# Hybrid layer: gated linear recurrence, sparse attention, gated output projection, layer norm

A Trainium2 kernel in Tile, and a series of changes to it. Each change is traced through the code, then its result is given.

The kernel projects 512 tokens through many 128-column weight tiles on TensorE, with each operand split into a high and a low float32r half and three matmuls per product. While those projections are traced, `_Weave` interleaves generator chains: `hgrn` runs the chunked linear recurrence, `cmp_kv` and `cmp_scores` the compressed attention, and `attn_scores`, `soften` and `values` the two causal key branches. `soften` transposes probabilities in 32x32 blocks into one `BIG` tile, DMAs move them into one `TURN` tile with keys on partitions, and `values` accumulates them in `pso` pairs. `weave.tick()` fixes the order in which chain code is traced, matmuls, DMAs and some marked instructions are kept in that order, and pool slots with Tile's dependencies order the rest. After the branch projections, the output matmul, the residual and the layer norm finish each 128-token tile.

## The kernel

This version passes the check below.

~~~python
from contextlib import ExitStack
import numpy as np
import concourse.bass as bass
import concourse.tile as tile
from concourse import mybir
from concourse._compat import with_exitstack
F32 = mybir.dt.float32
F32R = mybir.dt.float32r
I32 = mybir.dt.int32
AF = mybir.ActivationFunctionType
ALU = mybir.AluOpType
AX = mybir.AxisListType
S = 512
DM = 1024
P = 128
KT = DM // P
NEG = -1.0e30
ALPHA = 2.0 ** 0.25
EPS = 1e-5
AHEAD = 1
FIRST = 2.0 ** -64
C_Q, C_KV, C_G, C_ZA, C_QB, C_F, C_I, C_ZB, C_GA, C_GB = (
    0, 512, 1280, 1304, 1816, 2328, 2840, 3352, 3864, 4888)
C_END = 5912
_COLS = {"kcmp": C_KV, "vcmp": C_KV + 128, "kslc": C_KV + 256, "v0": C_KV + 384,
         "kwin": C_KV + 512, "v1": C_KV + 640}
for _n, _c, _k in (("qb", C_QB, 4), ("q", C_Q, 4), ("zb", C_ZB, 4), ("za", C_ZA, 4),
                   ("ga", C_GA, 8), ("gb", C_GB, 8)):
    _COLS.update({"%s%d" % (_n, _i): _c + 128 * _i for _i in range(_k)})
SEQ = "kslc q0 kwin q1 v q2 q3 kcmp vcmp zb0 zb1 zb2 zb3 za0 za1 za2 za3".split()
M_TILES = ("qb0 qb1 qb2 qb3 " + " ".join(SEQ).replace(" v ", " v0 v1 ") + " "
           "ga0 gb0 ga1 gb1 ga2 gb2 ga3 gb3 ga4 gb4 ga5 gb5 ga6 gb6 ga7 gb7").split()
M_INDEX = {n: i for i, n in enumerate(M_TILES)}
NB = 4 + len(M_TILES)
NV, PV = 256 + 24, 320
BRANCH = [("b", 0), ("b", 2), ("b", 4), ("a", 0), ("a", 2), ("b", 6), ("a", 4), ("a", 6)]
def _columns(name):
    c = np.arange(_COLS[name], _COLS[name] + 128)
    if name[0] == "q" and name[1] != "b" or name[:2] == "za":
        c = _COLS[name[:-1] + "0"] + 64 * int(name[-1]) + np.r_[0:64, 256:320]
    return c
O_LB = NB
O_NG = O_LB + 8
O_PEK = O_NG + 4
O_PEV = O_PEK + 16
O_END = O_PEV + 16
K_ID, K_TRI, K_CM, K_RV, K_SM, K_COS, K_SIN, K_MASK, K_END = (
    0, 128, 256, 384, 388, 900, 1412, 1924, 2436)
D = dict(h0=8, h2=4, h3=6, h4=2, h5=8, h6=4, n0=3, n1=2, n2=9, c0=1, c1=6, c2=7, c3=7, r0=5, p0=4, p1=9, p2=1,
         s0=10, s2=0, s3=1, v0=10, v1=10, v2=9, v3=11, e0=4, e1=3, t0=2, t1=4, t2=3, t3=1, t4=2, a5=1)
class _Weave:
    def __init__(self):
        self.now, self.runs, self.late, self.held = 0, [], [], 0
    def start(self, chain, delay=0):
        self.runs.append([chain, self.now + delay])
    def tick(self):
        for run in list(self.runs):
            if run[1] <= self.now:
                wait = next(run[0], None)
                if wait is None:
                    self.runs.remove(run)
                else:
                    run[1] = self.now + wait
        for work in self.late:
            work()
        self.late.clear()
        self.now += 1
    def claim(self, ticks):
        while self.now < self.held:
            yield 1
        self.held = self.now + ticks
    def drain(self):
        while self.runs:
            self.tick()
@with_exitstack
def layer_kernel(ctx: ExitStack, tc: tile.TileContext, xT, xn, w0, wi, wf, wv, small, brow, consts,
                 w1, w2, wbr, wout, lng, lnb, out):
    nc = tc.nc
    V, A, G = nc.vector, nc.scalar, nc.gpsimd
    class T:
        @staticmethod
        def matmul(*a, **k):
            return tc.keep_in_program_order(nc.tensor.matmul(*a, **k))
        @staticmethod
        def transpose(*a, **k):
            return tc.keep_in_program_order(nc.tensor.transpose(*a, **k))
    def dma(o, i):
        tc.keep_in_program_order(nc.sync.dma_start(o, i))
    cst = ctx.enter_context(tc.tile_pool(name="cst", bufs=1))
    strm = ctx.enter_context(tc.tile_pool(name="strm", bufs=3))
    t2 = ctx.enter_context(tc.tile_pool(name="t2", bufs=57))
    t4 = ctx.enter_context(tc.tile_pool(name="t4", bufs=3))
    big = ctx.enter_context(tc.tile_pool(name="big", bufs=1))
    turn = ctx.enter_context(tc.tile_pool(name="turn", bufs=1))
    sm = ctx.enter_context(tc.tile_pool(name="sm", bufs=8))
    pa = ctx.enter_context(tc.tile_pool(name="pa", bufs=2, space=bass.MemoryType.PSUM))
    pss = ctx.enter_context(tc.tile_pool(name="pss", bufs=2, space=bass.MemoryType.PSUM))
    pst = ctx.enter_context(tc.tile_pool(name="pst", bufs=2, space=bass.MemoryType.PSUM))
    pso = ctx.enter_context(tc.tile_pool(name="pso", bufs=2, space=bass.MemoryType.PSUM))
    def T2(n=512, dt=F32):
        return t2.tile([P, n], dt, name="t2", tag="t2")
    def T4():
        return t4.tile([P, 1024], F32R, name="t4", tag="t4")
    def BIG():
        return big.tile([P, 4096], F32, name="big", tag="big")
    def TURN():
        return turn.tile([P, 4096], F32R, name="turn", tag="turn")
    def SM(n, name):
        return sm.tile([P, n], F32, name="sm_" + name, tag="sm")
    def PA():
        return pa.tile([P, 512], F32, name="pa", tag="pa")
    def PS():
        return pss.tile([P, 512], F32, name="pss", tag="pss")
    def PT():
        return pst.tile([P, 512], F32, name="pst", tag="pst")
    def PO():
        return pso.tile([P, 512], F32, name="pso", tag="pso")
    def dma_act(o, i):
        tc.keep_in_program_order(A.dma_start(o, i))
    def act_set(name):
        return tc.keep_in_program_order(A.preload_act_table_set(name)).ins
    def split2(src, dst_hi, dst_lo):
        A.copy(dst_hi, src)
        V.tensor_tensor(dst_lo, src, dst_hi.bitcast(F32), ALU.subtract)
    first = T2(), T2()
    halves = slice(0, 256), slice(256, 512)
    for n in halves:
        dma(first[0][:, n], xT[:, 0, n])
        dma_act(first[1][:, n], w0[0][:, n])
    act_set("sigmoid_and_others")
    zero = T2(128)
    V.memset(zero, 0.0)
    warm = PO()
    for _ in range(7):
        T.matmul(warm[:, 0:128], zero, zero, start=True, stop=True)
    sml = cst.tile([P, O_END], F32, name="sml")
    con = cst.tile([P, K_SM], F32, name="con")
    xh, xl = [], []
    fps = [PO(), PO(), PS(), PS()]
    for kt in range(KT):
        xr, wr = first if kt == 0 else (T2(), T2())
        if kt:
            dma(xr, xT[:, kt])
            dma(wr, w0[kt])
        if kt == 4:
            dma(sml, small)
        h, l, wh, wl = T2(dt=F32R), T2(dt=F32R), T2(dt=F32R), T2(dt=F32R)
        xh.append(h)
        xl.append(l)
        if kt == 0:
            for n in halves:
                A.copy(h[:, n], xr[:, n])
                tc.keep_in_program_order(V.tensor_copy(wh[:, n], wr[:, n]))
                tc.keep_in_program_order(V.tensor_tensor(l[:, n], xr[:, n], h[:, n].bitcast(F32), ALU.subtract))
                tc.keep_in_program_order(V.tensor_tensor(wl[:, n], wr[:, n], wh[:, n].bitcast(F32), ALU.subtract))
            for i, j in ((0, 0), (1, 0), (0, 1), (1, 1)):
                for a, b in ((wh, h), (wh, l), (wl, h)):
                    for m in (2 * j, 2 * j + 1):
                        T.matmul(fps[m][:, halves[i]], a[:, 128 * m:128 * m + 128], b[:, halves[i]],
                                 start=i == 0 and a is wh and b is h, stop=False)
            continue
        A.copy(h, xr)
        V.tensor_copy(wh, wr)
        V.tensor_tensor(l, xr, h.bitcast(F32), ALU.subtract)
        V.tensor_tensor(wl, wr, wh.bitcast(F32), ALU.subtract)
        for a, b in ((wh, h), (wh, l), (wl, h)):
            for m in range(4):
                T.matmul(fps[m], a[:, 128 * m:128 * m + 128], b, start=False,
                         stop=kt == KT - 1 and a is wl)
    order = M_TILES + ["br%s%d" % b for b in BRANCH]
    raws, parts = {}, {}
    def load(i):
        if i < len(order) and i not in raws:
            raws[i] = strm.tile([P, 1024], F32, name="wraw", tag="wraw")
            dma(raws[i], wf[i] if i < len(M_TILES) else wbr[i - len(M_TILES)])
    def split(i):
        if i < len(order) and i not in parts:
            hi = strm.tile([P, 1024], F32R, name="whi", tag="whi")
            lo = strm.tile([P, 1024], F32R, name="wlo", tag="wlo")
            split2(raws[i], hi, lo)
            parts[i] = hi, lo
    for i in range(3):
        load(i)
    smask, cosT, sinT, amask = [T2() for _ in range(4)]
    dma(con, consts[:, 0:K_SM])
    for i, t in enumerate((smask, cosT, sinT, amask)):
        dma(t, consts[:, K_SM + 512 * i:K_SM + 512 * i + 512])
    ident = con[:, K_ID:K_ID + 128]
    tri = con[:, K_TRI:K_TRI + 128].bitcast(I32)
    cmask = con[:, K_CM:K_CM + 128].rearrange("p (i n) -> p i n", n=32)
    rvalid = con[:, K_RV:K_RV + 4]
    def bias(m):
        return sml[:, m:m + 1]
    ones = cst.tile([P, 32], F32, name="ones")
    G.memset(ones, 1.0 / 128.0)
    hbias = cst.tile([P, NB], F32, name="hbias")
    epst = cst.tile([P, 1], F32, name="epst")
    G.memset(epst, EPS)
    V.tensor_scalar(hbias, sml[:, 0:NB], 0.5, None, ALU.mult)
    attn_sb = [T2() for _ in range(4)]
    for t in attn_sb:
        G.memset(t, 0.0)
    kcB = cst.tile([P, 32], F32, name="kcB")
    vv = cst.tile([P, 4, 2, 256], F32R, name="vv")
    asum = cst.tile([P, 4, 512], F32, name="asum")
    vcB = cst.tile([P, 128], F32, name="vcB")
    split(0)
    sig_f = []
    for m in range(4):
        s = T2()
        A.activation(s, fps[m], AF.Sigmoid, bias=bias(m))
        sig_f.append(s)
    split(1)
    weave = _Weave()
    def proj(name):
        i = M_INDEX[name]
        load(i + 3)
        split(i + 2)
        hi, lo = parts[i]
        ps = PA()
        for kt in range(KT):
            if kt % 2 == 0:
                weave.tick()
            c = slice(128 * kt, 128 * kt + 128)
            T.matmul(ps, hi[:, c], xh[kt], start=kt == 0, stop=False)
            T.matmul(ps, hi[:, c], xl[kt], start=False, stop=False)
            T.matmul(ps, lo[:, c], xh[kt], start=False, stop=kt == KT - 1)
        return ps, 4 + i
    def proj_i(tt):
        c = slice(128 * tt, 128 * tt + 128)
        ps = PA()
        for kt in range(KT):
            if kt % 2 == 0:
                weave.tick()
            T.matmul(ps, xh[kt][:, c], wis[kt][0], start=kt == 0, stop=False)
            T.matmul(ps, xh[kt][:, c], wis[kt][1], start=False, stop=False)
            T.matmul(ps, xl[kt][:, c], wis[kt][0], start=False, stop=kt == KT - 1)
        v = T2()
        tc.keep_in_program_order(V.tensor_tensor(v, ps, bri, ALU.add))
        vi.append(v)
    vtail = []
    def split_vtail():
        for k in range(2):
            raw, hi, lo = T2(NV), T2(NV, F32R), T2(NV, F32R)
            dma(raw, wv[k])
            split2(raw, hi, lo)
            vtail.append((hi, lo))
    def proj_v():
        i = M_INDEX["v0"]
        load(i + 3)
        split(i + 2)
        load(i + 4)
        for tt in range(4):
            c = slice(128 * tt, 128 * tt + 128)
            ps = PA()
            for kt in range(KT):
                if kt % 4 == 0:
                    weave.tick()
                if kt < 6:
                    n = slice(PV * (kt % 3), PV * (kt % 3) + NV)
                    hi, lo = (t[:, n] for t in parts[i + kt // 3])
                else:
                    hi, lo = vtail[kt - 6]
                T.matmul(ps[:, 0:NV], xh[kt][:, c], hi, start=kt == 0, stop=False)
                T.matmul(ps[:, 0:NV], xh[kt][:, c], lo, start=False, stop=False)
                T.matmul(ps[:, 0:NV], xl[kt][:, c], hi, start=False, stop=kt == KT - 1)
            v = T2(NV)
            tc.keep_in_program_order(V.tensor_tensor(v, ps[:, 0:NV], brv, ALU.add))
            vd = vv[:, tt].rearrange("p b (g c) -> p b g c", c=64)
            v4 = v[:, 0:256].rearrange("p (b g c) -> p b g c", b=2, c=64)
            split2(v4, vd[:, :, 0:4:3], vd[:, :, 1:3])
            G.tensor_copy(gat[:, tt], v[:, 256:NV])
            vts.append(vv[:, tt])
        gates()
        split(i + 3)
    def silu_tile(name):
        ps, m = proj(name)
        s, dst = T2(), T2()
        A.activation(s, ps, AF.Sigmoid, bias=bias(m))
        V.scalar_tensor_tensor(dst, ps, bias(m), s, ALU.add, ALU.mult)
        return dst
    def evac(name):
        ps, m = proj(name)
        r = T2()
        A.activation(r, ps, AF.Identity, bias=bias(m))
        return r
    def chunks(ap):
        return ap.rearrange("p (t c s) -> p t c s", c=2, s=64)
    def transpose4(src, n=4):
        ps = PT()
        for j in range(n):
            T.transpose(ps[:, 128 * j:128 * j + 128], src[:, 128 * j:128 * j + 128], ident)
        return ps
    lbt = cst.tile([P, 8], F32, name="lbt")
    lb, oml = lbt[:, 0:4], lbt[:, 4:8]
    def lower_bounds():
        l0, l1 = sml[:, O_LB:O_LB + 4], sml[:, O_LB + 4:O_LB + 8]
        lmx, lex = SM(4, "lmx"), SM(8, "lex")
        V.tensor_tensor(lmx, l0, l1, ALU.max)
        V.tensor_tensor(lex[:, 0:4], l0, lmx, ALU.subtract)
        V.tensor_tensor(lex[:, 4:8], l1, lmx, ALU.subtract)
        A.activation(lex, lex, AF.Exp)
        V.tensor_tensor(lmx, lex[:, 0:4], lex[:, 4:8], ALU.add)
        V.reciprocal(lmx, lmx)
        V.tensor_tensor(lb, lex[:, 0:4], lmx, ALU.mult)
        V.tensor_scalar(oml, lb, -1.0, 1.0, ALU.mult, ALU.add)
    ob = [None] * 4
    klf, osq, exps, zs = {}, {}, [], {}
    ngh = cst.tile([P, 4], F32, name="ngh")
    V.tensor_scalar(ngh, sml[:, O_NG:O_NG + 4], 0.5, None, ALU.mult)
    def hgrn(h):
        k, lf = klf[h]
        b = T2()
        V.tensor_tensor_scan(b, smask, lf, 0.0, ALU.mult, ALU.add)
        bc, qc = chunks(b), chunks(qs[h])
        bl = bc[:, :, :, 63]
        cm = SM(16, "cm").rearrange("p (w t c) -> p w t c", w=2, c=2)
        V.memset(cm[:, 0, :, 1], 0.0)
        V.tensor_copy(cm[:, 0, :, 0], bl[:, :, 0])
        V.tensor_tensor(cm[:, 1, :, 0], bl[:, :, 0], bl[:, :, 1], ALU.add)
        V.tensor_copy(cm[:, 1, :, 1], bl[:, :, 1])
        eb, e1, e2 = T2(), T2(), T2()
        for w, e in ((1, e2), (0, e1)):
            V.tensor_tensor(chunks(e), cm[:, w].unsqueeze(3).to_broadcast([P, 4, 2, 64]), bc, ALU.subtract)
        yield D["h2"]
        qp = T2()
        qpc = chunks(qp)
        A.activation(e2, e2, AF.Exp)
        A.activation(qpc[:, :, 0], chunks(e1)[:, :, 0], AF.Exp, scale=-1.0)
        A.activation(e1, e1, AF.Exp)
        A.activation(eb, b, AF.Exp)
        dlab = SM(4, "dlab")
        A.activation(dlab, cm[:, 1, :, 0], AF.Exp)
        V.tensor_tensor(e2, e2, k, ALU.mult)
        yield D["h3"]
        V.tensor_tensor(e1, e1, k, ALU.mult)
        qeM = T2()
        ebc, qmc = chunks(eb), chunks(qeM)
        V.tensor_tensor(qpc[:, :, 1], qc[:, :, 1], ebc[:, :, 1], ALU.mult)
        V.scalar_tensor_tensor(qpc[:, :, 0], qc[:, :, 0], FIRST, qpc[:, :, 0], ALU.mult, ALU.mult)
        V.scalar_tensor_tensor(qmc[:, :, 0], qc[:, :, 0], FIRST, ebc[:, :, 0], ALU.mult, ALU.mult)
        V.tensor_tensor(qmc[:, :, 1], qpc[:, :, 1], ebc[:, :, 0, 63:64].to_broadcast([P, 4, 64]), ALU.mult)
        yield D["h4"]
        kMT = T2()
        ps = transpose4(e2, 3)
        A.copy(kMT[:, 0:384], ps[:, 0:384])
        pst_ = PS()
        for t in range(4):
            c = slice(128 * t, 128 * t + 128)
            T.matmul(pst_[:, c], e1[:, c], qp[:, c], start=True, stop=True)
        at = attn_sb[h]
        V.copy_predicated(at.rearrange("p (t s) -> p t s", s=128), tri.unsqueeze(1).to_broadcast([P, 4, 128]),
                          pst_.rearrange("p (t s) -> p t s", s=128))
        yield D["h5"]
        while len(vi) < 4:
            yield 1
        vt = [vi[t][:, 128 * h:128 * h + 128] for t in range(4)]
        pu = PS()
        for t in range(3):
            c = slice(128 * t, 128 * t + 128)
            T.matmul(pu[:, c], kMT[:, c], vt[t], start=True, stop=True)
        st = T2()
        V.tensor_copy(st[:, 0:128], pu[:, 0:128])
        for t in (1, 2):
            c = slice(128 * t, 128 * t + 128)
            V.scalar_tensor_tensor(st[:, c], st[:, 128 * t - 128:128 * t], dlab[:, t:t + 1], pu[:, c],
                                   ALU.mult, ALU.add)
        yield D["h6"]
        po = PO()
        for t in range(4):
            c = slice(128 * t, 128 * t + 128)
            T.matmul(po[:, c], vt[t], at[:, c], start=t == 0, stop=False)
        for t in range(1, 4):
            c = slice(128 * t, 128 * t + 128)
            T.matmul(po[:, c], st[:, 128 * t - 128:128 * t], qeM[:, c], start=False, stop=t == 3)
        o, sq = T2(), T2()
        A.activation(chunks(o)[:, :, 0], chunks(po)[:, :, 0], AF.Identity, scale=1.0 / FIRST)
        A.copy(chunks(o)[:, :, 1], chunks(po)[:, :, 1])
        A.activation(sq, o, AF.Square)
        osq[h] = o, sq
    def hgrn_norm():
        while len(osq) < 4:
            yield 1
        yield D["n0"]
        pm = PS()
        for h in range(4):
            T.matmul(pm[32 * h:32 * h + 32], ones, osq[h][1], start=True, stop=True)
        rs = T2()
        V.tensor_scalar(rs, pm, EPS, None, ALU.add)
        yield D["n1"]
        nat = act_set("natural_log_exp_and_others")
        with tc.issue_after(nat):
            A.activation(rs, rs, AF.Ln)
            A.activation(rs, rs, AF.Exp, scale=-0.5)
        exps.append(act_set("exp_and_others"))
        rms = []
        for h in range(4):
            rms.append(T2())
            for b in range(4):
                dma(rms[h][32 * b:32 * b + 32], rs[32 * h:32 * h + 32])
            yield 3
        yield D["n2"] - 9
        for h in range(4):
            while "zb%d" % h not in zs:
                yield 1
            o = osq[h][0]
            G.tensor_tensor(o, o, rms[h], ALU.mult)
            yield 2
            V.scalar_tensor_tensor(o, o, ngh[:, h:h + 1], zs["zb%d" % h], ALU.mult, ALU.mult)
            ob[h] = T2(dt=F32R), T2(dt=F32R)
            split2(o, *ob[h])
            yield 1
    def cmp_hidden(a, de):
        tt = T2()
        for g in range(2):
            for r in range(2):
                dma(tt[64 * r:64 * r + 64, 256 * g:256 * g + 256],
                            de[64 * g:64 * g + 64, 256 * r:256 * r + 256])
        mv = [T2(), T2()]
        mvv = [t.rearrange("p (j g n) -> p j g n", j=8, g=2) for t in mv]
        for t in mvv:
            G.memset(t[:, :, :, 31], 0.0)
        yield D["c0"]
        pe = sml[:, (O_PEK, O_PEV)[a]:(O_PEK, O_PEV)[a] + 16]
        ttv = tt.rearrange("p (g n e) -> p g n e", g=2, e=8)
        for jh in range(2):
            V.tensor_tensor(mvv[jh][:, :, :, 0:31], ttv[:, :, jh:jh + 31].rearrange("p g n e -> p e g n"),
                            pe[:, 8 * jh:8 * jh + 8].unsqueeze(2).unsqueeze(3).to_broadcast([P, 8, 2, 31]),
                            ALU.add)
        mvs[a] = mv
    mvs, ready = [None, None], set()
    def cmp_kv():
        yield D["c1"]
        while None in mvs:
            yield 1
        yield from weave.claim(5)
        hp = PS()
        for j in range(16):
            for a in range(2):
                T.matmul(hp[64 * a:64 * a + 64, 0:128], mvs[a][j // 8][:, 64 * (j % 8):64 * (j % 8) + 64],
                         w1s[a][j // 4][:, 128 * (j % 4):128 * (j % 4) + 128], start=j == 0, stop=j == 15)
            if j == 7:
                yield 1
        he, hs = T2(128), T2(128)
        A.activation(he, hp[:, 0:128], AF.Exp, scale=-1.0)
        V.tensor_scalar(he, he, 1.0, None, ALU.add)
        V.reciprocal(he, he)
        V.tensor_tensor(hs, hp[:, 0:128], he, ALU.mult)
        yield D["c2"]
        yield from weave.claim(2)
        ps = PT()
        T.transpose(ps[:, 0:128], hs, ident)
        hT = T2()
        V.tensor_copy(hT[:, 0:64], ps[:, 0:64])
        V.tensor_copy(hT[:, 64:320].rearrange("p (g r n) -> p g r n", g=2, r=4),
                      ps[:, 64:128].rearrange("p (g n) -> p g n", g=2).unsqueeze(2).to_broadcast([P, 2, 4, 32]))
        yield D["c3"]
        yield from weave.claim(2)
        ps = PT()
        T.matmul(ps[:, 0:64], w2s[:, 0:128], hT[:, 0:64], start=True, stop=False)
        for g in range(2):
            T.matmul(ps[:, 64 + 64 * g:128 + 64 * g], hT[:, 64 + 128 * g:192 + 128 * g], w2s[:, 128:192],
                     start=False, stop=g == 1)
        for g in range(2):
            V.tensor_copy(kcB[64 * g:64 * g + 64], ps[64 * g:64 * g + 64, 32 * g:32 * g + 32])
        A.copy(vcB, ps[:, 64:192])
        ready.add("cmp")
    gat = cst.tile([P, 4, 24], F32, name="gat")
    gv = gat.rearrange("p i (h b) -> p i h b", b=3)
    def gates():
        gflat = gat.rearrange("p i c -> p (i c)")
        A.activation(gflat, gflat, AF.Exp, scale=-1.0)
        V.tensor_scalar(gflat, gflat, 1.0, 2.0, ALU.add, ALU.mult)
        V.reciprocal(gflat, gflat)
        V.tensor_tensor(gv[:, :, :, 0], gv[:, :, :, 0], rvalid.unsqueeze(2).to_broadcast([P, 4, 8]), ALU.mult)
        ready.add("gates")
    def rope(raw):
        rot, r = T2(), T2()
        for b in range(4):
            dma(rot[32 * b:32 * b + 32], raw[32 * (b ^ 1):32 * (b ^ 1) + 32])
        V.tensor_tensor(r, raw, cosT, ALU.mult)
        return r, rot
    KH = cst.tile([P, 2, 512], F32R, name="kh")
    KL = cst.tile([P, 2, 512], F32R, name="kl")
    def keys(br, raw):
        r, rot = rope(raw)
        yield D["r0"]
        V.tensor_tensor(rot, rot, sinT, ALU.mult)
        V.tensor_tensor(r, r, rot, ALU.add)
        split2(r, KH[:, br], KL[:, br])
        ready.add("keys%d" % br)
    QAB = {}
    def queries(m, q):
        r, rot = rope(q)
        yield D["r0"]
        V.tensor_tensor(rot, rot, sinT, ALU.mult)
        V.tensor_tensor(r, r, rot, ALU.add)
        QAB[m] = T2(dt=F32R), T2(dt=F32R)
        split2(r, *QAB[m])
    PTc = {}
    def cmp_scores():
        while "cmp" not in ready or len(qraw) < 4:
            yield 1
        yield from weave.claim(2)
        pg = PS(), PS()
        for m in range(4):
            for g in range(2):
                gs = slice(64 * g, 64 * g + 64)
                T.matmul(pg[g][32 * m:32 * m + 32], kcB[gs], qraw[m][gs], start=True, stop=True)
        sT = T2(), T2()
        A.copy(sT[0], pg[0])
        V.tensor_copy(sT[1], pg[1])
        yield D["p2"]
        for g in range(2):
            weave.start(cmp_probs(g, sT[g]), 2 * g)
    def cmp_probs(g, src):
        yield from weave.claim(2)
        ps = transpose4(src)
        s = T2()
        s3 = s.rearrange("p (x n) -> p x n", n=32)
        V.tensor_tensor(s.rearrange("p (i m n) -> p i m n", i=4, n=32),
                        ps.rearrange("p (i m n) -> p i m n", i=4, n=32),
                        cmask.unsqueeze(2).to_broadcast([P, 4, 4, 32]), ALU.add)
        mx = SM(16, "mx")
        V.tensor_reduce(mx, s3, AX.X, ALU.max)
        V.tensor_tensor(s3, s3, mx.unsqueeze(2).to_broadcast([P, 16, 32]), ALU.subtract)
        A.activation(s, s, AF.Exp, scale=0.125)
        yield D["p0"]
        while "gates" not in ready:
            yield 1
        V.tensor_reduce(mx, s3, AX.X, ALU.add)
        V.reciprocal(mx, mx)
        mxm = mx.rearrange("p (i m) -> p i m", i=4)
        V.tensor_tensor(mxm, mxm, gv[:, :, 4 * g:4 * g + 4, 0], ALU.mult)
        V.tensor_tensor(s3, s3, mx.unsqueeze(2).to_broadcast([P, 16, 32]), ALU.mult)
        yield D["p1"]
        yield from weave.claim(2)
        ps = transpose4(s)
        PTc[g] = T2()
        A.copy(PTc[g], ps)
    units = [(i, brs) for i in range(3, -1, -1) for brs in (((0,), (1,)) if i >= 2 else ((0, 1),))]
    turned, spent, finished, accs = [0], [0], [0], {}
    blocks = []
    def attn_scores():
        blocks.append(BIG())
        for u, (i, brs) in enumerate(units):
            n, nb = 128 * (i + 1), len(brs)
            for ms in ((0, 1, 2, 3),) if i == 0 else ((0, 1), (2, 3)):
                while not {"keys%d" % b for b in brs} <= ready or not set(ms) <= set(QAB):
                    yield 1
                yield from weave.claim(D["e0"])
                nm = len(ms)
                mn, den, ts = SM(2 * nm * nb, "mn"), SM(2 * nm * nb, "dn"), {}
                dsts = {}
                for z, m in enumerate(ms):
                    if i or z % 2 == 0:
                        pg = (PS(), PS()) if z < nm // 2 else (PT(), PT())
                    qh, ql = (t[:, 128 * i:128 * i + 128] for t in QAB[m])
                    for s, (q, k) in enumerate(((qh, KH), (qh, KL), (ql, KH))):
                        for ab in range(2):
                            r = slice(64 * ab, 64 * ab + 64)
                            d = dsts[m, ab] = pg[ab][:, 256 * (z % 2) * (i == 0):][:, 0:nb * n]
                            if nb == 1:
                                kk = k[r, brs[0], 0:n]
                            else:
                                d, kk = d.rearrange("p (b k) -> p b k", b=2), k[r, :, 0:n]
                            T.matmul(d, q[r], kk, start=s == 0, stop=s == 2)
                def masked(ms=ms, dsts=dsts, mn=mn, den=den, ts=ts, n=n, nb=nb):
                    for z, m in enumerate(ms):
                        for ab in range(2):
                            p = ts[m, ab] = T2()
                            for x in range(nb):
                                c, h = slice(n * x, n * x + n), (ab * len(ms) + z) * nb + x
                                V.tensor_tensor_reduce(out=p[:, c], in0=dsts[m, ab][:, c], in1=amask[:, 512 - n:512],
                                                       op0=ALU.add, op1=ALU.min, scale=-0.125, scalar=3.0e38,
                                                       accum_out=mn[:, h:h + 1])
                                A.activation(p[:, c], p[:, c], AF.Exp, bias=mn[:, h:h + 1], scale=-1.0,
                                             accum_out=den[:, h:h + 1])
                weave.late.append(masked)
                weave.start(soften(u, ms, ts, den), D["e1"])
                yield D["v%d" % i]
    def soften(u, ms, ts, den):
        i, brs = units[u]
        n, nb, nm = 128 * (i + 1), len(brs), len(ms)
        while "gates" not in ready:
            yield 1
        V.reciprocal(den, den)
        den4 = den.rearrange("p (g m b) -> p g m b", g=2, m=nm)
        gate = gv[:, i, :, 1 + brs[0]:1 + brs[0] + nb].rearrange("p (g m) b -> p g m b", g=2)
        V.tensor_tensor(den4, den4, gate[:, :, ms[0]:ms[0] + nm], ALU.mult)
        for ab in range(2):
            for z, m in enumerate(ms):
                for x in range(nb):
                    c, h = slice(n * x, n * x + n), (ab * nm + z) * nb + x
                    if z % 2:
                        A.mul(ts[m, ab][:, c], ts[m, ab][:, c], den[:, h:h + 1])
                    else:
                        V.tensor_scalar(ts[m, ab][:, c], ts[m, ab][:, c], den[:, h:h + 1], None, ALU.mult)
        yield D["t0"]
        while turned[0] < u:
            yield 1
        nst = nb * (i + 1)
        view = blocks[0].rearrange("p (c h s) -> p c h s", h=8, s=32)
        for ab in range(2):
            for m in ms:
                V.transpose(view[:, 0:4 * nst, 4 * ab + m], ts[m, ab][:, 0:128 * nst].rearrange("p (c s) -> p c s", s=32))
        if ms[-1] == 3:
            yield D["t3"]
            while spent[0] < u:
                yield 1
            w = TURN()
            to = w.bitcast(F32)[:, 0:1024 * nst].rearrange("p (c a x) -> p c a x", a=4, x=256)
            of = blocks[0][:, 0:1024 * nst].rearrange("p (c b x) -> p c b x", b=4, x=256)
            for a in range(4):
                for b in range(4):
                    dma(to[32 * b:32 * b + 32, :, a], of[32 * a:32 * a + 32, :, b])
            turned[0] = u + 1
            yield D["t1"]
            for st in range(nst):
                weave.start(values(u, st, w[:, 1024 * st:1024 * st + 1024]), D["t4"] * st)
    def values(u, st, wf):
        i, brs = units[u]
        br, j = brs[st // (i + 1)], st % (i + 1)
        hi = T4()
        split2(wf.bitcast(F32), hi, wf)
        yield D["t2"]
        if (br, j) == (0, 0):
            accs[i] = PO(), PO()
        for ab in range(2):
            for k, t in enumerate((hi, wf)):
                T.matmul(accs[i][ab], vts[j][:, br, 128 * ab:128 * ab + 128],
                         t.rearrange("p (a g x) -> p a g x", a=4, g=2)[:, :, ab],
                         start=(br, j) == (0, 0) and k == 0, stop=(br, j) == (1, i) and k == 1)
        if st == (i + 1) * len(brs) - 1:
            spent[0] += 1
        if (br, j) == (1, i):
            acc, o = accs[i], T2()
            for ab in range(2):
                own, other = slice(64 * ab, 64 * ab + 64), slice(64 - 64 * ab, 128 - 64 * ab)
                A.copy(o[own], acc[ab][other])
                s, t = (x.rearrange("p (a m s) -> p a m s", a=4, m=4) for x in (o, acc[ab]))
                dst = asum[own, :, 128 * i:128 * i + 128].rearrange("p m (a s) -> p a m s", a=4)
                if "sum" in ready:
                    V.tensor_tensor(o[own], o[own], acc[ab][own], ALU.add)
                    V.tensor_tensor(dst, dst, s[own], ALU.add)
                else:
                    V.tensor_tensor(dst, s[own], t[own], ALU.add)
            finished[0] += 1
    def attn_sum():
        while len(PTc) < 2:
            yield 1
        yield from weave.claim(3)
        pc = [PO(), PO(), PT(), PT()]
        for g in range(2):
            for m in range(4):
                rows = slice(32 * m, 32 * m + 32)
                T.matmul(pc[m][64 * g:64 * g + 64], vcB[rows, 64 * g:64 * g + 64], PTc[g][rows],
                         start=True, stop=True)
        for m in (2, 3, 0, 1):
            c = 512 - 128 * finished[0]
            if c:
                (A.copy, V.tensor_copy)[m % 2](asum[:, m, 0:c], pc[m][:, 0:c])
            if c < 512:
                V.tensor_tensor(asum[:, m, c:512], asum[:, m, c:512], pc[m][:, c:512], ALU.add)
        ready.add("sum")
        while finished[0] < 4:
            yield 1
        yield D["a5"]
        for m in range(4):
            while "za%d" % m not in zs:
                yield 1
            r = asum[:, m]
            V.tensor_tensor(r, r, zs["za%d" % m], ALU.mult)
            oa[m] = T2(dt=F32R), T2(dt=F32R)
            split2(r, *oa[m])
            yield 1
    oa = [None] * 4
    vi, vts, wis = [], [], []
    bri, brv = T2(), T2(NV)
    dma(bri, brow[:, 0:512].to_broadcast([P, 512]))
    dma(brv, brow[:, 512:512 + NV].to_broadcast([P, NV]))
    qs = []
    wish = TURN()
    for m in range(4):
        his = wish[:, 1024 * m:1024 * m + 1024]
        for kt in (2 * m, 2 * m + 1):
            raw, hi, lo = T2(), his[:, 512 * (kt % 2):512 * (kt % 2) + 512], T2(dt=F32R)
            dma(raw, wi[kt])
            split2(raw, hi, lo)
            wis.append((hi, lo))
        qs.append(silu_tile("qb%d" % m))
    w2s = T2(192)
    w1b = BIG()
    w1s = [[w1b[:, 2048 * a + 512 * j:2048 * a + 512 * j + 512] for j in range(4)] for a in range(2)]
    dma(w2s, w2)
    for a in range(2):
        for j in range(4):
            dma(w1s[a][j], w1[a, :, 512 * j:512 * j + 512])
    nat = act_set("natural_log_exp_and_others")
    with tc.issue_after(nat):
        lower_bounds()
        for h in range(4):
            k, lf = T2(), T2()
            fg = sig_f[h]
            V.tensor_scalar(fg, fg, oml[:, h:h + 1], lb[:, h:h + 1], ALU.mult, ALU.add)
            V.tensor_scalar(k, fg, -1.0, 1.0, ALU.mult, ALU.add)
            A.activation(lf, fg, AF.Ln)
            klf[h] = k, lf
    exps.append(act_set("exp_and_others"))
    def cmp_tile(a, name):
        ps, m = proj(name)
        de = T2()
        A.activation(de.rearrange("p (r u) -> p r u", r=2), ps.rearrange("p (u r) -> p r u", r=2),
                     AF.Identity, bias=bias(m))
        weave.start(cmp_hidden(a, de))
    qraw = []
    def q_tile(m):
        qraw.append(evac("q%d" % m))
        weave.start(queries(m, qraw[m]))
    for t in range(4):
        weave.start(hgrn(t), D["h0"])
        proj_i(t)
    for name in SEQ:
        if name[1:] == "cmp":
            cmp_tile("kv".index(name[0]), name)
            if name[0] == "v":
                weave.start(cmp_kv())
            continue
        if name[0] == "k":
            weave.start(keys(int(name == "kwin"), evac(name)))
            continue
        if name[0] == "q":
            m = int(name[1])
            if m == 0:
                split_vtail()
            q_tile(m)
            if m == 1:
                weave.start(hgrn_norm(), D["s2"])
            if m == 3:
                weave.start(cmp_scores(), D["s3"])
                weave.start(attn_sum())
            continue
        if name == "v":
            weave.start(attn_scores(), D["s0"])
            proj_v()
            continue
        ps, m = proj(name)
        z, t = T2(), T2()
        A.activation(z, ps, AF.Identity, bias=bias(m))
        with tc.issue_after(exps[-1]):
            A.activation(t, ps, AF.Tanh, bias=hbias[:, m:m + 1], scale=0.5)
        V.scalar_tensor_tensor(z, t, 1.0, z, ALU.add, ALU.mult)
        zs[name] = z
    wo, woraw = [], {}
    def load_out(kt):
        if 0 <= kt < 8:
            woraw[kt] = [T2(), T2()]
            for hf in range(2):
                dma(woraw[kt][hf], wout[kt, :, 512 * hf:512 * hf + 512])
    def minus_mean(src, scale=1.0):
        s = SM(2, "rsum")
        for hf in range(2):
            A.activation(src[hf], src[hf], AF.Identity, scale=scale, accum_out=s[:, hf:hf + 1])
        nm = SM(1, "nm")
        V.tensor_scalar(nm, s[:, 0:1], s[:, 1:2], -1.0 / DM, ALU.add, ALU.mult)
        return nm
    wmean = {}
    def mean_out(kt):
        wmean[kt] = minus_mean(woraw[kt])
    def split_out(kt):
        hl = [(T2(dt=F32R), T2(dt=F32R)) for _ in range(2)]
        nm = wmean[kt]
        for raw, (hi, lo) in zip(woraw[kt], hl):
            A.activation(hi, raw, AF.Identity, bias=nm)
            V.scalar_tensor_tensor(lo, raw, nm, hi.bitcast(F32), ALU.add, ALU.subtract)
        wo.append(hl)
    def out_ahead(n):
        n += AHEAD
        load_out(n + 2)
        if 0 <= n < 8:
            split_out(n)
        if 0 <= n + 1 < 8:
            mean_out(n + 1)
    gm = {}
    for i in range(8):
        for c in "ab":
            name = "g%s%d" % (c, i)
            ps, m = proj(name)
            gm[name] = T2()
            with tc.issue_after(exps[-1]):
                A.activation(gm[name], ps, AF.Tanh, bias=hbias[:, m:m + 1], scale=0.5)
            out_ahead(2 * i + "ab".index(c) - 16)
    y, rb = [], {}
    lg, lbn = [T2(), T2()], [T2(), T2()]
    for n, (mix, m0) in enumerate(BRANCH):
        i = len(M_TILES) + n
        load(i + 3)
        split(i + 2)
        hi, lo = parts[i]
        if mix == "a" and m0 == 0:
            weave.drain()
        for m in (m0, m0 + 1):
            ps = (PA, PS)[m % 2]()
            for kt in range(4):
                if kt % 2 == 0:
                    weave.tick()
                o4 = (oa if mix == "a" else ob)[kt]
                c = slice(512 * (m - m0) + 128 * kt, 512 * (m - m0) + 128 * kt + 128)
                T.matmul(ps, hi[:, c], o4[0], start=kt == 0, stop=False)
                T.matmul(ps, hi[:, c], o4[1], start=False, stop=False)
                T.matmul(ps, lo[:, c], o4[0], start=False, stop=kt == 3)
            r = T2()
            V.scalar_tensor_tensor(r, gm["g%s%d" % (mix, m)], 1.0, ps, ALU.add, ALU.mult)
            if mix == "b":
                rb[m] = r
            else:
                V.tensor_tensor(r, r, rb[m], ALU.add)
                hl = T2(dt=F32R), T2(dt=F32R)
                split2(r, *hl)
                y.append(hl)
        out_ahead(n)
    for hf in range(2):
        n = slice(512 * hf, 512 * hf + 512)
        dma(lg[hf], lng[:, n].to_broadcast([P, 512]))
        dma(lbn[hf], lnb[:, n].to_broadcast([P, 512]))
    nat = act_set("sqrt_and_others")
    resb = BIG()
    res = [[resb[:, 1024 * tt + 512 * hf:1024 * tt + 512 * hf + 512] for hf in range(2)] for tt in range(4)]
    for tt in range(4):
        for hf in range(2):
            dma(res[tt][hf], xn[128 * tt:128 * tt + 128, 512 * hf:512 * hf + 512])
        nm = minus_mean(res[tt], ALPHA)
        for hf in range(2):
            A.activation(res[tt][hf], res[tt][hf], AF.Identity, bias=nm)
    eye, r2h, r2l = T2(128, F32R), T2(256, F32R), T2(256, F32R)
    rlast = res[3][1][:, 256:512]
    V.tensor_copy(eye, ident)
    A.activation(r2h, rlast, AF.Identity, scale=2.0)
    V.scalar_tensor_tensor(r2l, rlast, 2.0, r2h.bitcast(F32), ALU.mult, ALU.subtract)
    def outputs(ps, tt, hf, a, b):
        c = slice(128 * tt, 128 * tt + 128)
        for kt in range(8):
            hi, lo = wo[kt][hf]
            T.matmul(ps, y[kt][0][:, c], hi[:, a:b], start=kt == 0, stop=False)
            T.matmul(ps, y[kt][0][:, c], lo[:, a:b], start=False, stop=False)
            T.matmul(ps, y[kt][1][:, c], hi[:, a:b], start=False, stop=kt == 7)
            yield kt
    for tt in range(3):
        bst = SM(12, "bst")
        xr = res[tt]
        bank = (PT, PO, PA)[tt]
        pso_ = bank(), bank()
        runs = [outputs(pso_[hf], tt, hf, 0, 512) for hf in range(2)]
        if tt == 0:
            for _ in zip(*runs):
                pass
        for hf in range(2):
            for _ in runs[hf]:
                pass
            V.scalar_tensor_tensor(xr[hf], pso_[hf], 0.5, xr[hf], ALU.mult, ALU.add)
            V.bn_stats(bst[:, 6 * hf:6 * hf + 6], xr[hf])
            V.tensor_tensor(xr[hf], xr[hf], lg[hf], ALU.mult)
        ag = SM(2, "ag")
        V.bn_aggr(ag, bst[:, 0:12])
        rs = SM(1, "rs")
        with tc.issue_after(nat):
            A.activation(rs, ag[:, 1:2], AF.Sqrt, bias=epst)
        V.reciprocal(rs, rs)
        for hf in range(2):
            V.scalar_tensor_tensor(xr[hf], xr[hf], rs[:, 0:1], lbn[hf], ALU.mult, ALU.add)
            dma(out[128 * tt:128 * tt + 128, 512 * hf:512 * hf + 512], xr[hf])
    xr, ss, junk = res[3], SM(4, "ss"), T2()
    for u, (hf, a, b) in enumerate(((0, 0, 512), (1, 0, 256))):
        ps = PS()[:, 0:b - a]
        for _ in outputs(ps, 3, hf, a, b):
            pass
        V.scalar_tensor_tensor(xr[hf][:, a:b], ps, 0.5, xr[hf][:, a:b], ALU.mult, ALU.add)
        A.activation(junk[:, 0:b - a], xr[hf][:, a:b], AF.Square, accum_out=ss[:, u:u + 1])
        V.tensor_tensor(xr[hf][:, a:b], xr[hf][:, a:b], lg[hf][:, a:b], ALU.mult)
    V.tensor_scalar(ss[:, 0:1], ss[:, 0:1], 1.0 / DM, EPS, ALU.mult, ALU.add)
    V.scalar_tensor_tensor(ss[:, 1:2], ss[:, 1:2], 1.0 / DM, ss[:, 0:1], ALU.mult, ALU.add)
    ps = PT()[:, 0:256]
    run = outputs(ps, 3, 1, 256, 512)
    next(run)
    T.matmul(ps, eye, r2h, start=False, stop=False)
    T.matmul(ps, eye, r2l, start=False, stop=False)
    for _ in run:
        pass
    with tc.issue_after(nat):
        A.activation(junk[:, 0:256], ps, AF.Square, scale=0.5, accum_out=ss[:, 2:3])
        A.activation(ss[:, 3:4], ss[:, 2:3], AF.Sqrt, scale=1.0 / DM, bias=ss[:, 1:2])
    V.scalar_tensor_tensor(rlast, ps, 0.5, lg[1][:, 256:512], ALU.mult, ALU.mult)
    V.reciprocal(ss[:, 3:4], ss[:, 3:4])
    for hf, a, b, store in ((0, 0, 512, dma), (1, 0, 256, dma_act), (1, 256, 512, dma)):
        V.scalar_tensor_tensor(xr[hf][:, a:b], xr[hf][:, a:b], ss[:, 3:4], lbn[hf][:, a:b], ALU.mult, ALU.add)
        store(out[384:512, 512 * hf + a:512 * hf + b], xr[hf][:, a:b])
def _constants():
    c = np.zeros((128, K_END), np.float32)
    p = np.arange(128)
    c[:, K_ID:K_ID + 128] = np.eye(128)
    c[:, K_TRI:K_TRI + 128] = p[:, None] <= p[None, :]
    n = np.arange(32)
    for i in range(4):
        t = 128 * i + p
        c[:, K_CM + 32 * i:K_CM + 32 * i + 32] = np.where(
            (16 * n[None, :] + 31 <= t[:, None]) & (n[None, :] < 31), 0.0, NEG)
        c[:, K_RV + i] = t >= 31
    c[:, K_SM:K_SM + 512] = np.arange(512) % 64 != 0
    inv = (np.float32(10000.0) ** (-np.arange(0, 64, 2, dtype=np.float32) / np.float32(64))).astype(np.float32)
    ang = np.arange(512, dtype=np.float32)[None, :] * inv[p % 32][:, None]
    c[:, K_COS:K_COS + 512] = np.cos(ang)
    c[:, K_SIN:K_SIN + 512] = np.sin(ang) * np.where(p % 64 < 32, -1.0, 1.0)[:, None]
    c[:, K_MASK + 384:K_MASK + 512] = np.where(p[None, :] <= p[:, None], 0.0, NEG)
    return c
def kernel(**inputs):
    import concourse.bacc as _bacc
    from concourse.bass_utils import run_bass_kernel_spmd as _run
    a = {k: np.asarray(v) for k, v in inputs.items()}
    x, w, b = a["x"][0], a["w_in"][0], a["b_in"][0]
    f32 = np.float32
    xT = np.ascontiguousarray(x.T.reshape(8, 128, 512).transpose(1, 0, 2))
    w0 = np.ascontiguousarray(w[:, C_F:C_F + 512].reshape(8, 128, 512))
    wi = np.ascontiguousarray(w[:, C_I:C_I + 512].reshape(8, 128, 512))
    wf = np.zeros((len(M_TILES), 128, 8, 128), f32)
    small = np.zeros((128, O_END), f32)
    for m in range(4):
        small[:, m] = b[C_F + 128 * m:C_F + 128 * m + 128]
    for m, name in enumerate(M_TILES):
        c = _columns(name)
        wf[m] = w[:, c].reshape(8, 128, 128).transpose(1, 0, 2)
        small[:, 4 + m] = b[c]
    cv = np.r_[C_KV + 384:C_KV + 512, C_KV + 640:C_KV + 768, C_G:C_G + 24]
    wv = w[:, cv].reshape(8, 128, NV)
    for j in range(2):
        t = wf[M_INDEX["v%d" % j]].reshape(128, 1024)
        for k in range(3):
            t[:, PV * k:PV * k + NV] = wv[3 * j + k]
    brow = np.concatenate([b[C_I:C_I + 512], b[cv]])[None]
    lbl = a["hgrn_lb_logits"]
    for r in range(2):
        small[:, O_LB + 4 * r:O_LB + 4 * r + 4] = lbl[r].reshape(4, 128).T
    small[:, O_NG:O_NG + 4] = a["hgrn_norm_g"][0].reshape(4, 128).T
    for o, n in ((O_PEK, "pe_cmp_k"), (O_PEV, "pe_cmp_v")):
        small[:, o:o + 16] = a[n][0].reshape(16, 128).T
    w1 = np.stack([a[n][0].reshape(16, 128, 128).transpose(1, 0, 2).reshape(128, 2048)
                   for n in ("w_cmp_k1", "w_cmp_v1")])
    w2 = np.concatenate([a["w_cmp_k2"][0], a["w_cmp_k2"][0], a["w_cmp_v2"][0]], axis=1)
    wb = np.stack([a["w_branch_a"][0].reshape(2, 4, 64, 1024).transpose(1, 0, 2, 3).reshape(512, 1024),
                   a["w_branch_b"][0]]).reshape(2, 4, 128, 8, 128)
    wbr = np.stack([np.concatenate([wb["ab".index(c), :, :, m + j].transpose(1, 0, 2).reshape(128, 512)
                                    for j in range(2)], axis=1) for c, m in BRANCH])
    arrays_in = dict(
        xT=xT, xn=x, w0=w0, wi=wi,
        wf=wf.reshape(len(M_TILES), 128, 1024), wv=wv[6:], small=small, brow=brow, consts=_constants(),
        w1=w1, w2=w2, wbr=wbr, wout=a["w_out"][0].reshape(8, 128, 1024),
        lng=a["ln_g"][0:1], lnb=a["ln_b"][0:1])
    nc = _bacc.Bacc("TRN2", target_bir_lowering=False, num_devices=1, dynamic_dma_scratch_size=1024)
    arrays, args = {}, []
    for name, v in arrays_in.items():
        v = np.ascontiguousarray(v)
        arrays["in_%s_dram" % name] = v
        args.append(nc.dram_tensor("in_%s_dram" % name, v.shape, mybir.dt.from_np(v.dtype),
                                   kind="ExternalInput").ap())
    args.append(nc.dram_tensor("out_0_dram", (S, DM), F32, kind="ExternalOutput").ap())
    with tile.TileContext(nc) as tc:
        layer_kernel(tc, *args)
    r = _run(nc, [arrays], core_ids=[0])
    return r.results[0]["out_0_dram"].reshape(1, S, DM)
~~~

## The check

Each version is built for the chip and then run in the instruction-level simulator with its race detector on. The run must end, and the outputs must be finite and agree with the reference within bounds. A version can fail by a data race (a PSUM bank conflict among them), a semaphore race, a deadlock, NaN or inf, wrong values, a read of memory that it has not written, or a refusal by the build. The simulator fills memory that was never written with NaN and refuses most reads of bytes that still belong to an earlier tile. Tile gives a tile its slot at its first write; tiles of one tag take their slots in the order in which the code first writes them, while other ready work may be reordered; a deadlock over slots is found when the kernel is built.

## Change 1, to the kernel above

This one passes the check and is taken as given; a later change starts from it.

~~~diff
--- before.py
+++ after.py
@@ -608,7 +608,7 @@
             yield D["t3"]
             while spent[0] < u:
                 yield 1
-            w = TURN()
+            w = turn.tile([P, 4096], F32R, name="turn", tag="turn")
             to = w.bitcast(F32)[:, 0:1024 * nst].rearrange("p (c a x) -> p c a x", a=4, x=256)
             of = blocks[0][:, 0:1024 * nst].rearrange("p (c b x) -> p c b x", b=4, x=256)
             for a in range(4):
~~~

## Change 2, to the kernel above

~~~diff
--- before.py
+++ after.py
@@ -33,7 +33,7 @@
 M_INDEX = {n: i for i, n in enumerate(M_TILES)}
 NB = 4 + len(M_TILES)
 NV, PV = 256 + 24, 320
-BRANCH = [("b", 0), ("b", 2), ("b", 4), ("a", 0), ("a", 2), ("b", 6), ("a", 4), ("a", 6)]
+BRANCH = [("b", 0), ("b", 2), ("b", 4), ("b", 6), ("a", 0), ("a", 2), ("a", 4), ("a", 6)]
 def _columns(name):
     c = np.arange(_COLS[name], _COLS[name] + 128)
     if name[0] == "q" and name[1] != "b" or name[:2] == "za":
@@ -46,8 +46,8 @@
 O_END = O_PEV + 16
 K_ID, K_TRI, K_CM, K_RV, K_SM, K_COS, K_SIN, K_MASK, K_END = (
     0, 128, 256, 384, 388, 900, 1412, 1924, 2436)
-D = dict(h0=8, h2=4, h3=6, h4=2, h5=8, h6=4, n0=3, n1=2, n2=9, c0=1, c1=6, c2=7, c3=7, r0=5, p0=4, p1=9, p2=1,
-         s0=10, s2=0, s3=1, v0=10, v1=10, v2=9, v3=11, e0=4, e1=3, t0=2, t1=4, t2=3, t3=1, t4=2, a5=1)
+D = dict(h0=6, h2=4, h3=7, h4=0, h5=7, h6=4, n0=7, n1=7, n2=0, c0=1, c1=5, c2=4, c3=1, r0=7, p0=3, p1=9, p2=2, s0=8,
+         s2=9, s3=0, v0=13, v1=6, v2=7, v3=8, e0=5, e1=5, t0=6, t1=5, t2=3, t3=5, t4=1, a5=4)
 class _Weave:
     def __init__(self):
         self.now, self.runs, self.late, self.held = 0, [], [], 0
@@ -482,12 +482,15 @@
         return r, rot
     KH = cst.tile([P, 2, 512], F32R, name="kh")
     KL = cst.tile([P, 2, 512], F32R, name="kl")
+    def turned_keys(ap, form):
+        return ap.rearrange(form, b=4, r=32)
     def keys(br, raw):
         r, rot = rope(raw)
         yield D["r0"]
         V.tensor_tensor(rot, rot, sinT, ALU.mult)
         V.tensor_tensor(r, r, rot, ALU.add)
-        split2(r, KH[:, br], KL[:, br])
+        split2(turned_keys(r, "p (c r b) -> p c b r"), turned_keys(KH[:, br], "p (c b r) -> p c b r"),
+               turned_keys(KL[:, br], "p (c b r) -> p c b r"))
         ready.add("keys%d" % br)
     QAB = {}
     def queries(m, q):
@@ -600,36 +603,37 @@
         while turned[0] < u:
             yield 1
         nst = nb * (i + 1)
-        view = blocks[0].rearrange("p (c h s) -> p c h s", h=8, s=32)
+        view = blocks[0][:, 0:1024 * nst].rearrange("p (b c h s) -> p c b h s", b=4, h=8, s=32)
         for ab in range(2):
             for m in ms:
-                V.transpose(view[:, 0:4 * nst, 4 * ab + m], ts[m, ab][:, 0:128 * nst].rearrange("p (c s) -> p c s", s=32))
+                V.transpose(view[:, :, :, 4 * ab + m],
+                            ts[m, ab][:, 0:128 * nst].rearrange("p (c b s) -> p c b s", b=4, s=32))
         if ms[-1] == 3:
             yield D["t3"]
             while spent[0] < u:
                 yield 1
             w = TURN()
-            to = w.bitcast(F32)[:, 0:1024 * nst].rearrange("p (c a x) -> p c a x", a=4, x=256)
-            of = blocks[0][:, 0:1024 * nst].rearrange("p (c b x) -> p c b x", b=4, x=256)
+            to = w.bitcast(F32)[:, 0:1024 * nst].rearrange("p (a x) -> p a x", a=4)
+            of = blocks[0][:, 0:1024 * nst].rearrange("p (b x) -> p b x", b=4)
             for a in range(4):
-                for b in range(4):
-                    dma(to[32 * b:32 * b + 32, :, a], of[32 * a:32 * a + 32, :, b])
+                dma(to[:, a], of[32 * a:32 * a + 32])
             turned[0] = u + 1
             yield D["t1"]
             for st in range(nst):
-                weave.start(values(u, st, w[:, 1024 * st:1024 * st + 1024]), D["t4"] * st)
-    def values(u, st, wf):
+                part = w[:, 0:1024 * nst].rearrange("p (a c x) -> p c a x", a=4, x=256)[:, st]
+                weave.start(values(u, st, part), D["t4"] * st)
+    def values(u, st, lo):
         i, brs = units[u]
         br, j = brs[st // (i + 1)], st % (i + 1)
-        hi = T4()
-        split2(wf.bitcast(F32), hi, wf)
+        hi = T4().rearrange("p (a x) -> p a x", a=4)
+        split2(lo.bitcast(F32), hi, lo)
         yield D["t2"]
         if (br, j) == (0, 0):
             accs[i] = PO(), PO()
         for ab in range(2):
-            for k, t in enumerate((hi, wf)):
+            for k, t in enumerate((hi, lo)):
                 T.matmul(accs[i][ab], vts[j][:, br, 128 * ab:128 * ab + 128],
-                         t.rearrange("p (a g x) -> p a g x", a=4, g=2)[:, :, ab],
+                         t[:, :, 128 * ab:128 * ab + 128],
                          start=(br, j) == (0, 0) and k == 0, stop=(br, j) == (1, i) and k == 1)
         if st == (i + 1) * len(brs) - 1:
             spent[0] += 1
@@ -650,7 +654,7 @@
         while len(PTc) < 2:
             yield 1
         yield from weave.claim(3)
-        pc = [PO(), PO(), PT(), PT()]
+        pc = [PS(), PS(), PT(), PT()]
         for g in range(2):
             for m in range(4):
                 rows = slice(32 * m, 32 * m + 32)
~~~

Key columns are permuted in `KH`/`KL`, each unit is turned by four wider DMAs, `BRANCH` and `D` are retuned, and `pc` moves to `PS`. Two things are to be checked: whether `amask` masks key columns in the order `KH` and `KL` hold them, and whether each DMA into `w` puts every key on its partition in `vts`.

`keys` reads `r` as `"p (c r b) -> p c b r"` and writes `KH` and `KL` as `"p (c b r) -> p c b r"` with `b=4, r=32`. Column 32b + r of a 128-column chunk therefore holds key 4r + b. Scores come out in that column order, and `masked` adds `amask[:, 512 - n:512]`. `_constants` still fills the last 128 mask columns with `p[None, :] <= p[:, None]`, which judges column x as key x. For query 2 of a block, columns 0, 1 and 2 stay open, and they hold keys 0, 4 and 8. Keys 1 and 2 sit in columns 32 and 64 and receive `NEG`. Every diagonal chunk of both branches is masked in the wrong order.

`V.transpose` leaves column s of block b on partition 32a + s, in run b of `of`. `dma(to[:, a], of[32 * a:32 * a + 32])` walks 32 partitions by four runs into 128 rows, so it lands on partition 4s + b, that key's partition in `vts`. This place holds.

Column 0 stays open in every row, so the softmax is finite. Future keys are weighed, allowed keys are dropped, and the output is wrong.

Verdict: it gives wrong values.

Result: the version gave wrong values.

~~~text
output 0 (1, 512, 1024): relative error 2.075e-02 (under 2e-2 is asked for); farthest at (0, 2, 144): 0.11932706832885742 for 3.361912250518799
~~~

## Change 3, on top of change 1

~~~diff
--- before.py
+++ after.py
@@ -100,11 +100,9 @@
     def T2(n=512, dt=F32):
         return t2.tile([P, n], dt, name="t2", tag="t2")
     def T4():
-        return t4.tile([P, 1024], F32R, name="t4", tag="t4")
+        return t4.tile([P, 2, 512], F32R, name="t4", tag="t4")
     def BIG():
         return big.tile([P, 4096], F32, name="big", tag="big")
-    def TURN():
-        return turn.tile([P, 4096], F32R, name="turn", tag="turn")
     def SM(n, name):
         return sm.tile([P, n], F32, name="sm_" + name, tag="sm")
     def PA():
@@ -621,7 +619,7 @@
     def values(u, st, wf):
         i, brs = units[u]
         br, j = brs[st // (i + 1)], st % (i + 1)
-        hi = T4()
+        hi = T4().rearrange("p b n -> p (b n)")
         split2(wf.bitcast(F32), hi, wf)
         yield D["t2"]
         if (br, j) == (0, 0):
@@ -638,13 +636,9 @@
             for ab in range(2):
                 own, other = slice(64 * ab, 64 * ab + 64), slice(64 - 64 * ab, 128 - 64 * ab)
                 A.copy(o[own], acc[ab][other])
-                s, t = (x.rearrange("p (a m s) -> p a m s", a=4, m=4) for x in (o, acc[ab]))
-                dst = asum[own, :, 128 * i:128 * i + 128].rearrange("p m (a s) -> p a m s", a=4)
-                if "sum" in ready:
-                    V.tensor_tensor(o[own], o[own], acc[ab][own], ALU.add)
-                    V.tensor_tensor(dst, dst, s[own], ALU.add)
-                else:
-                    V.tensor_tensor(dst, s[own], t[own], ALU.add)
+                V.tensor_tensor(o[own], o[own], acc[ab][own], ALU.add)
+            dst = asum[:, :, 128 * i:128 * i + 128].rearrange("p m (a s) -> p a m s", a=4)
+            V.tensor_tensor(dst, dst, o.rearrange("p (a m s) -> p a m s", a=4, m=4), ALU.add)
             finished[0] += 1
     def attn_sum():
         while len(PTc) < 2:
@@ -657,12 +651,7 @@
                 T.matmul(pc[m][64 * g:64 * g + 64], vcB[rows, 64 * g:64 * g + 64], PTc[g][rows],
                          start=True, stop=True)
         for m in (2, 3, 0, 1):
-            c = 512 - 128 * finished[0]
-            if c:
-                (A.copy, V.tensor_copy)[m % 2](asum[:, m, 0:c], pc[m][:, 0:c])
-            if c < 512:
-                V.tensor_tensor(asum[:, m, c:512], asum[:, m, c:512], pc[m][:, c:512], ALU.add)
-        ready.add("sum")
+            (A.copy, V.tensor_copy)[m % 2](asum[:, m], pc[m])
         while finished[0] < 4:
             yield 1
         yield D["a5"]
@@ -680,11 +669,10 @@
     dma(bri, brow[:, 0:512].to_broadcast([P, 512]))
     dma(brv, brow[:, 512:512 + NV].to_broadcast([P, NV]))
     qs = []
-    wish = TURN()
     for m in range(4):
-        his = wish[:, 1024 * m:1024 * m + 1024]
+        his = T4()
         for kt in (2 * m, 2 * m + 1):
-            raw, hi, lo = T2(), his[:, 512 * (kt % 2):512 * (kt % 2) + 512], T2(dt=F32R)
+            raw, hi, lo = T2(), his[:, kt % 2], T2(dt=F32R)
             dma(raw, wi[kt])
             split2(raw, hi, lo)
             wis.append((hi, lo))
~~~

The high halves of `wi` move from `TURN` into four `T4` tiles, and `values` now always adds into `asum`, which `attn_sum` always copies whole. Two things are to be checked: whether four `his` tiles, all read by every `proj_i`, can pass through the three `t4` slots, and whether `attn_sum` writes `asum` before any `values` chain adds to it.

`split2` writes `his` for `m` = 0 to 3 before any `proj_i` is traced, and `t4` has `bufs=3`. Each `his` backs two entries of `wis`, and each of the four `proj_i` calls reads all eight. Matmuls are issued through `tc.keep_in_program_order`.

The tiles of `m` = 0, 1 and 2 hold the three slots. The fourth tile's first write, `A.copy(dst_hi, src)`, waits for one of them. The first tile is released only after `proj_i(3)` has read `wis[0]` and `wis[1]`, and the other two also need `proj_i(3)`. Those matmuls stand behind the matmul of `proj_i(0)` on `wis[6]`, which reads the fourth tile. The copy waits for a slot, the slot for `proj_i(3)`, that for `proj_i(0)`, and that for the copy.

`asum` holds a second fault. Counting ticks from zero, `values` closes `accs[3]` at tick 113 and adds into columns 384 to 511, while `attn_sum` first writes `asum` at tick 123. The add reads unwritten bytes and the copy then overwrites it. The slot circle is met first, because it stops the build before anything runs.

Verdict: it deadlocks.

Result: the version deadlocked.

~~~text
DeadlockException: Deadlock detected!
Tile t4_513 (needed by I-517, InstTensorCopy from kernel.py::121) is waiting for a slot of tag 't4' (without tag= or offset=, a tile's tag is its name) of pool 't4' (bufs=3); all of that tag's slots are held by t4_375, t4_421, t4_467.
If the tiles on a line above must be live at the same time, raise bufs= for their tag or give some of them another tag.
  line 953, in kernel: with tile.TileContext(nc) as tc:
~~~

## Change 4, to the kernel above

~~~diff
--- before.py
+++ after.py
@@ -33,7 +33,7 @@
 M_INDEX = {n: i for i, n in enumerate(M_TILES)}
 NB = 4 + len(M_TILES)
 NV, PV = 256 + 24, 320
-BRANCH = [("b", 0), ("b", 2), ("b", 4), ("a", 0), ("a", 2), ("b", 6), ("a", 4), ("a", 6)]
+BRANCH = [("b", 0), ("b", 2), ("b", 4), ("b", 6), ("a", 0), ("a", 2), ("a", 4), ("a", 6)]
 def _columns(name):
     c = np.arange(_COLS[name], _COLS[name] + 128)
     if name[0] == "q" and name[1] != "b" or name[:2] == "za":
@@ -600,10 +600,11 @@
         while turned[0] < u:
             yield 1
         nst = nb * (i + 1)
-        view = blocks[0].rearrange("p (c h s) -> p c h s", h=8, s=32)
+        view = blocks[0][:, 0:1024 * nst].rearrange("p (b c h s) -> p c b h s", b=4, h=8, s=32)
         for ab in range(2):
             for m in ms:
-                V.transpose(view[:, 0:4 * nst, 4 * ab + m], ts[m, ab][:, 0:128 * nst].rearrange("p (c s) -> p c s", s=32))
+                V.transpose(view[:, :, :, 4 * ab + m],
+                            ts[m, ab][:, 0:128 * nst].rearrange("p (c b s) -> p c b s", b=4, s=32))
         if ms[-1] == 3:
             yield D["t3"]
             while spent[0] < u:
@@ -617,19 +618,20 @@
             turned[0] = u + 1
             yield D["t1"]
             for st in range(nst):
-                weave.start(values(u, st, w[:, 1024 * st:1024 * st + 1024]), D["t4"] * st)
-    def values(u, st, wf):
+                part = w[:, 0:1024 * nst].rearrange("p (a c x) -> p c a x", a=4, x=256)[:, st]
+                weave.start(values(u, st, part), D["t4"] * st)
+    def values(u, st, lo):
         i, brs = units[u]
         br, j = brs[st // (i + 1)], st % (i + 1)
-        hi = T4()
-        split2(wf.bitcast(F32), hi, wf)
+        hi = T4().rearrange("p (a x) -> p a x", a=4)
+        split2(lo.bitcast(F32), hi, lo)
         yield D["t2"]
         if (br, j) == (0, 0):
             accs[i] = PO(), PO()
         for ab in range(2):
-            for k, t in enumerate((hi, wf)):
+            for k, t in enumerate((hi, lo)):
                 T.matmul(accs[i][ab], vts[j][:, br, 128 * ab:128 * ab + 128],
-                         t.rearrange("p (a g x) -> p a g x", a=4, g=2)[:, :, ab],
+                         t[:, :, 128 * ab:128 * ab + 128],
                          start=(br, j) == (0, 0) and k == 0, stop=(br, j) == (1, i) and k == 1)
         if st == (i + 1) * len(brs) - 1:
             spent[0] += 1
@@ -650,7 +652,7 @@
         while len(PTc) < 2:
             yield 1
         yield from weave.claim(3)
-        pc = [PO(), PO(), PT(), PT()]
+        pc = [PS(), PS(), PT(), PT()]
         for g in range(2):
             for m in range(4):
                 rows = slice(32 * m, 32 * m + 32)
~~~

`blocks[0]` and `w` are re-laid with the 32-row block index outside the key chunk, `BRANCH` is reordered, and `pc` takes two `PS` tiles. Two things are to be checked: whether the `of` and `to` views address the same layout that `view` writes and `part` reads when `nst` exceeds one, and whether `pc` obtains its `PS` slots without a circular wait.

`view` places 256-column run (b, c) of `blocks[0]` at index `nst` * b + c. The unchanged `of` splits the same bytes as `"p (c b x) -> p c b x"` and takes (c, b) from index 4c + b. `to` writes (c, a) at index 4c + a of `w`, while `part` reads (a, c) at `nst` * a + c. These agree only for `nst` = 1, and the six units have `nst` = 4, 4, 3, 3, 4 and 2.

Take the last unit, `nst` = 2. For query block 0, `part` 0 reads index 0 of `w`. Its partitions 32 to 63 came from index 1 of `blocks[0]`, where `view` put b = 0, c = 1: window-branch weights of keys 0 to 31. `values` multiplies them by the selected-branch values of keys 32 to 63. For query block 1 it reads index 2, which `to` filled from query block 2.

`pc` is traced at tick 123, between the scores at 115 and 126. `masked` ran within tick 115, so both `PS` slots come free and no circle forms. All runs are written, so the sums are finite but mix keys, branches and queries.

Verdict: it gives wrong values.

Result: the version gave wrong values.

~~~text
output 0 (1, 512, 1024): relative error 2.415e-02 (under 2e-2 is asked for); farthest at (0, 2, 902): 9.631011009216309 for 5.75834846496582
~~~

## Change 5, to the kernel above

~~~diff
--- before.py
+++ after.py
@@ -650,7 +650,7 @@
         while len(PTc) < 2:
             yield 1
         yield from weave.claim(3)
-        pc = [PO(), PO(), PT(), PT()]
+        pc = [PS(), PS(), PT(), PT()]
         for g in range(2):
             for m in range(4):
                 rows = slice(32 * m, 32 * m + 32)
~~~

In `attn_sum`, the first two of the four `pc` accumulators are taken from the `pss` pool instead of `pso`. Two things are to be checked: whether the `PS` tiles from `attn_scores`, read by the deferred `masked`, can be released before `pc` needs their slots, and whether the `pso` slots still rotate without a circular wait between `hgrn` and `accs`.

`attn_scores` takes two `PS` tiles right after `weave.claim(D["e0"])`, which holds 4 ticks, and appends `masked` to `weave.late`. `tick()` runs that list before it advances `now`, and `attn_sum` passes `weave.claim(3)` only when `now` reaches `held`. Counted from zero, scores are traced at ticks 115 and 126 and `pc` at 123, while `ga2` accumulates in `PA`. Of all matmuls, the PSUM reads in `masked` need only ones that precede those of `pc` on TensorE. `hp` and the `pg` of `cmp_scores` were read before `PTc` filled, and the branch loop's `PS` tiles start at tick 170. Both slots are released by earlier code, and `pc` is read in its own step, before the scores at 126.

`pso` has two slots. `hgrn` writes and reads `po` with no yield between, the last time at tick 60, and `accs[3]` opens at 84. A unit takes `TURN()` only after `spent[0]` reaches `u`, so the step that reads one `accs` pair precedes the step that opens the next. Every taker waits on earlier code only, and no circle forms.

Verdict: it passes the check.

Result: the version passed the check.

## Change 6, to the kernel above

~~~diff
--- before.py
+++ after.py
@@ -33,7 +33,7 @@
 M_INDEX = {n: i for i, n in enumerate(M_TILES)}
 NB = 4 + len(M_TILES)
 NV, PV = 256 + 24, 320
-BRANCH = [("b", 0), ("b", 2), ("b", 4), ("a", 0), ("a", 2), ("b", 6), ("a", 4), ("a", 6)]
+BRANCH = [("b", 0), ("b", 2), ("b", 4), ("b", 6), ("a", 0), ("a", 2), ("a", 4), ("a", 6)]
 def _columns(name):
     c = np.arange(_COLS[name], _COLS[name] + 128)
     if name[0] == "q" and name[1] != "b" or name[:2] == "za":
~~~

`BRANCH` is reordered so that all four "b" pairs are projected before any "a" pair, which also moves the `weave.drain()` call one pair later. Two things are to be checked: whether all chains, now ticked through ("b", 6) before the drain, still take `pso` and other slots without a circular wait, and whether the `t2` slots suffice with all eight `rb` tiles live.

Each pair in the branch loop ticks four times, so, counting from zero, `("b", 6)` covers ticks 180 to 183 and the drain starts at 184. `attn_scores` traced its last scores at tick 164, so no chain takes a `PS` tile while the loop holds one. `accs[1]` was read at tick 173; `values` opens `accs[0]` at 182 and reads it at 183. The loop's own PSUM tiles are only `PA` and `PS`, so both `pso` slots are free by earlier code. `ob` was complete at tick 90, and `drain()` finishes `oa` before `("a", 0)` reads it. `wbr` is built from `BRANCH`, so the weights follow the order.

After the drain `t2` holds 8 `oa`, 8 `rb`, 8 `gm`, 20 `wo` and 4 `woraw` tiles: 48 of 57. `ob` has had its last reader. Each "a" tile then trades one `gm` and one `rb` for two `y` tiles. The last pair starts with 8 `oa`, 32 `wo`, 12 `y`, 2 `rb` and 2 `gm`, 56 in all, and `r` makes 57. The slots suffice.

Verdict: it passes the check.

Result: the version passed the check.

## Change 7, to the kernel above

~~~diff
--- before.py
+++ after.py
@@ -46,8 +46,8 @@
 O_END = O_PEV + 16
 K_ID, K_TRI, K_CM, K_RV, K_SM, K_COS, K_SIN, K_MASK, K_END = (
     0, 128, 256, 384, 388, 900, 1412, 1924, 2436)
-D = dict(h0=8, h2=4, h3=6, h4=2, h5=8, h6=4, n0=3, n1=2, n2=9, c0=1, c1=6, c2=7, c3=7, r0=5, p0=4, p1=9, p2=1,
-         s0=10, s2=0, s3=1, v0=10, v1=10, v2=9, v3=11, e0=4, e1=3, t0=2, t1=4, t2=3, t3=1, t4=2, a5=1)
+D = dict(h0=6, h2=4, h3=7, h4=0, h5=5, h6=3, n0=6, n1=7, n2=4, c0=1, c1=5, c2=5, c3=4, r0=5, p0=5, p1=5, p2=2, s0=8,
+         s2=5, s3=0, v0=10, v1=8, v2=7, v3=8, e0=4, e1=3, t0=6, t1=5, t2=4, t3=5, t4=1, a5=0)
 class _Weave:
     def __init__(self):
         self.now, self.runs, self.late, self.held = 0, [], [], 0
~~~

Only the delay table `D` changes, so the weave traces its chains at different ticks relative to the projections and to each other. Two things are to be checked: whether `attn_sum` takes its `PO` tiles for `pc` only when no `accs` pair is still accumulating, and whether the `cmp_kv` matmuls reading `w1b` precede on TensorE any matmul depending on `blocks[0]`, which needs its slot.

Ticks are counted from zero with the new delays. `accs[3]` opens at tick 94, and the last `values` step of unit 1 reads it at tick 116, raising `finished[0]` to 1. The second `PTc` tile is set at 118, and `attn_sum` passes `weave.claim(3)` at 120, where `pc` is written and read in one step. `accs[2]` opens at 130. The two `pso` slots therefore pass from one pair to `pc` to the next pair, each freed by earlier code. With `finished[0]` at 1, `c` is 384: columns 0 to 383 are copied and 384 to 511 are added, so the block that `values` wrote survives.

`w1b` and `blocks[0]` share the single `big` slot. The first `V.transpose` into `blocks[0]` is traced at tick 65, and `cmp_kv` reads `w1b` at 77 and 78. Those matmuls need `mvs`, the `w1` DMAs and `hp`, none of which comes from `blocks[0]`, and these vector instructions are not kept in program order. The DMAs in `cmp_hidden` are traced at 68 and 72, ahead of the first one out of `blocks[0]` at 84. The first matmul that depends on `blocks[0]` is in `values` at 94, behind 78 on TensorE. The transpose waits without a circle.

Verdict: it passes the check.

Result: the version passed the check.
